# A change to a kernel

A Trainium2 kernel in raw Bass. Each change is traced through the code before it is run; then its result is given, and at the end why.

## The inputs

From the reference program:

~~~python
D_MODEL = 1024
BATCH = 1
SEQ = 512
DEPTH = 2
DEC_BATCH = 8
DEC_SEQ = 8
PAST_LEN = 4096
PAGE_SIZE = 128
N_MIXERS = 2
N_HEADS = 4
DK = D_MODEL // 8
DV = D_MODEL // 4
QK_W = N_HEADS * DK
V_W = N_HEADS * DV
CONV_W = 4
GATE_RANK = 16
GLA_NORMALIZER = 16.0
D_FF = ((8 * D_MODEL // 3 + 255) // 256) * 256
MLSTM_CHUNK = 64
GLA_CHUNK = 32
N_MLSTM = (DEPTH + 1) // 2
N_GLA = DEPTH // 2
EPS = 1e-6
kernel_name = 'hybrid_mlstm_gla_macaron_step'
_drawn_inputs = setup_inputs
def setup_inputs(seed: int = 0) -> dict:
    key = jax.random.key(seed)
    ks = jax.random.split(key, 24)
    nrm = lambda k, shape, s: jax.random.normal(k, shape, jnp.float32) * s
    mlstm_in_w = 2 * QK_W + 2 * V_W + 2 * N_HEADS
    gla_in_w = 2 * QK_W + 2 * V_W + GATE_RANK
    f_bias = jnp.linspace(3.0, 6.0, N_HEADS, dtype=jnp.float32)[None, :] + nrm(ks[15], (N_MLSTM, N_HEADS), 0.01)
    return {
        'x_prompt': nrm(ks[0], (BATCH, SEQ, D_MODEL), 1.0),
        'x_sample': nrm(ks[1], (DEC_BATCH, DEC_SEQ, D_MODEL), 1.0),
        'state_mlstm_C': nrm(ks[2], (N_MLSTM, DEC_BATCH, N_HEADS, DK, DV), 0.5),
        'state_mlstm_n': nrm(ks[3], (N_MLSTM, DEC_BATCH, N_HEADS, DK), 0.5),
        'state_mlstm_m': nrm(ks[4], (N_MLSTM, DEC_BATCH, N_HEADS), 0.5),
        'state_mlstm_conv': nrm(ks[5], (N_MLSTM, DEC_BATCH, CONV_W - 1, 2 * QK_W), 1.0),
        'state_gla_S': nrm(ks[6], (N_GLA, DEC_BATCH, N_HEADS, DK, DV), 0.5),
        'norm_w': 1.0 + nrm(ks[7], (DEPTH, 3, D_MODEL), 0.02),
        'final_norm_w': 1.0 + nrm(ks[8], (D_MODEL,), 0.02),
        'ffn_w_gate': nrm(ks[9], (DEPTH, 2, D_MODEL, D_FF), D_MODEL ** -0.5),
        'ffn_w_up': nrm(ks[10], (DEPTH, 2, D_MODEL, D_FF), D_MODEL ** -0.5),
        'ffn_w_down': nrm(ks[11], (DEPTH, 2, D_FF, D_MODEL), D_FF ** -0.5),
        'mlstm_w_in': nrm(ks[12], (N_MLSTM, D_MODEL, mlstm_in_w), D_MODEL ** -0.5),
        'mlstm_conv_w': nrm(ks[13], (N_MLSTM, CONV_W, 2 * QK_W), CONV_W ** -0.5),
        'mlstm_conv_b': nrm(ks[14], (N_MLSTM, 2 * QK_W), 0.01),
        'mlstm_b_i': nrm(ks[16], (N_MLSTM, N_HEADS), 0.1),
        'mlstm_b_f': f_bias,
        'mlstm_hnorm_w': 1.0 + nrm(ks[17], (N_MLSTM, V_W), 0.02),
        'mlstm_w_out': nrm(ks[18], (N_MLSTM, V_W, D_MODEL), V_W ** -0.5),
        'gla_w_in': nrm(ks[19], (N_GLA, D_MODEL, gla_in_w), D_MODEL ** -0.5),
        'gla_w_a2': nrm(ks[20], (N_GLA, GATE_RANK, QK_W), GATE_RANK ** -0.5),
        'gla_b_a': nrm(ks[21], (N_GLA, QK_W), 0.01),
        'gla_hnorm_w': 1.0 + nrm(ks[22], (N_GLA, V_W), 0.02),
        'gla_w_out': nrm(ks[23], (N_GLA, V_W, D_MODEL), V_W ** -0.5),
    }
def setup_inputs(seed=0):
    import zlib
    import numpy as np
    out = dict(_drawn_inputs(seed))
    spreads = {}
    factors = {'final_norm_w': 2.995, 'mlstm_hnorm_w': 3.27, 'gla_b_a': 8.0, 'gla_hnorm_w': 6.328}
    for name, (base, spread) in spreads.items():
        noise = np.random.default_rng([zlib.crc32(name.encode()), seed]).standard_normal(out[name].shape)
        drawn = base * np.exp(spread * noise) if base else spread * noise
        out[name] = __import__('jax').numpy.asarray(drawn.astype(out[name].dtype))
    for name, factor in factors.items():
        out[name] = (out[name] * factor).astype(out[name].dtype)
    return out
~~~

## The kernel

This version passes the check below. Parts that the changes do not touch are left out, as marked.

~~~python
import concourse.bass as bass
from concourse import mybir
from contextlib import ExitStack
import numpy as np
D_MODEL = 1024
SEQ, DEC_BATCH, DEC_SEQ = 512, 8, 8
N_HEADS, DK, DV = 4, 128, 256
CONV_W = 4
GATE_RANK = 16
GLA_NORMALIZER = 16.0
D_FF = 2816
EPS = 1e-6
P = 128
SAMPLE = DEC_BATCH * DEC_SEQ
TOK = SAMPLE + SEQ
HALF_TOK = TOK // 2
KT_X = D_MODEL // P
GROUPS = ((0, 8), (8, 8), (16, 6))
N_CH = SEQ // P
TT = 1 + N_CH
TILE_AT = [0] + [SAMPLE + P * c for c in range(N_CH)]
# ... lines 22 to 26 left out
QK_SCALE = DK ** -0.5
# ... lines 28 to 34 stand in the diff
        for part in ("a", "mixer", "b"):
            norm = 3 * layer + ("a", "mixer", "b").index(part)
            if part == "mixer":
                for kind, pairs in (("QK", 4), ("MIX", 8), ("OUT", 4)):
                    out.append(dict(kind=kind, pairs=pairs, base=pair, mixer=layer, norm=norm, k=KT_X))
                    pair += pairs
# ... lines 41 to 51 stand in the diff
                out.append(dict(kind="D", pairs=4, base=pair, ffn=ffn, norm=norm, k=k, k0=k0,
                                group=g, hidden=hidden, last=g == len(GROUPS) - 1))
                pair += 4
    return out, pair
PHASES, N_PAIRS = schedule()
# ... lines 57 to 59 left out
    ones = np.ones((P, P), np.float32)
    causal = np.where(s <= t, 0.0, NEG).astype(np.float32)
    same = (s // DEC_SEQ == t // DEC_SEQ) & (s <= t)
# ... lines 63 to 73 left out
C_ID, C_ONE, C_CAUSAL, C_CAUSAL_S = 0, P, 2 * P, 3 * P
# ... lines 75 to 79 left out
GATES = F_AT + N_HEADS
G_LOW = KT_X * GATES
# ... lines 82 to 88 left out
UNIT = KT_X // 2 * P
GU = 4 * UNIT
RAW_LOW = KT_X * P
RAW_UP = RAW_LOW + TOK
# ... lines 93 to 97 left out
def program(nc, io):
# ... lines 99 to 101 left out
    with ctx:
        def sb(name, shape, dt=f32):
            return ctx.enter_context(nc.sbuf_tensor(name, shape, dt))
        def sem(name):
            return ctx.enter_context(nc.semaphore(name))
        x = sb("x", [P, KT_X, TOK])
        inner = ExitStack()
        xn_hi, xn_lo = sb("xn_hi", [P, KT_X, TOK], f32r), sb("xn_lo", [P, KT_X, TOK], f32r)
# ... lines 110 to 116 left out
        th_hi = inner.enter_context(nc.sbuf_tensor("th_hi", [P, 4, 4, HALF_TOK], f32r))
# ... lines 118 to 120 left out
        rstd = sb("rstd", [P, TOK])
        rstd_tok = sb("rstd_tok", [P, TT])
        norm_w = sb("norm_w", [P, N_NORMS, KT_X])
# ... lines 124 to 126 left out
        conv_w = inner.enter_context(nc.sbuf_tensor("conv_w", [P, KT_X, CONV_W + 1], f32))
# ... lines 128 to 147 left out
        th_lo = inner.enter_context(nc.sbuf_tensor("th_lo", [P, 4, 4, HALF_TOK], f32r))
# ... lines 149 to 153 left out
        k_hl = sb("k_hl", [P, DK], f32r)
# ... lines 155 to 161 stand in the diff
        def bc(i):
            return raw[:, i, RAW_LOW:RAW_UP]
        ident, ones = cst[:, C_ID:C_ID + P], cst[:, C_ONE:C_ONE + P]
# ... lines 165 to 170 left out
        def T(i):
            return scratch[:, i, :]
        def T2(i):
            return scratch[:, i:i + 2, :]
        def cut2(ap):
            return ap.rearrange("p (c n) -> p c n", c=2)
# ... lines 177 to 180 left out
        def bcast_mid(ap, n):
            return ap.unsqueeze(1).to_broadcast([ap.shape[0], n, ap.shape[1]])
# ... lines 183 to 202 left out
        def half_of(ap, c):
            return ap[..., c * HALF_TOK:(c + 1) * HALF_TOK]
# ... lines 205 to 211 left out
        W12_AT, W11_AT, S3_AT, S1_AT, W22_AT = 0, UNIT, RAW_UP - UNIT, RAW_UP, RAW_UP + UNIT
        def raw_unit(half, at):
            return raw[:, half, at:at + UNIT]
# ... lines 215 to 228 stand in the diff
        U2_COPY, U4_COPY = T(3)[:, FIRST], T(3)[:, SECOND]
        PIECES = ((0, CUT), (CUT, TOK))
        raw_full = [sem(f"raw_full{s}") for s in range(4)]
        sums_full = [sem(f"sums_full{half}") for half in range(2)]
        x_in = [sem(f"x_in{i}") for i in range(4)]
        norm_in, const_in, state_in, state_out, out_done = (sem(n) for n in (
            "norm_in", "const_in", "state_in", "state_out", "out_done"))
# ... lines 236 to 244 stand in the diff
            "xn_hi_done", "sq_done", "xn_ready", "ssq_done", "var_ready", "rstd_ready"))
# ... lines 246 to 262 left out
        zero_done, keys_b_done, hsq_sum, vs_hi_done, vs_lo_done, pool_chain = (
            sem(n) for n in ("zero_done", "keys_b_done", "hsq_sum", "vs_hi_done", "vs_lo_done", "pool_chain"))
# ... lines 265 to 269 left out
        N_CONST = len(io["small"]) - 1
        CONST_ALL = 16 * N_CONST
        block = ctx.enter_context(nc.Block())
        @block.sync
        def _(sp):
# ... lines 275 to 287 left out
            def load(ph, i, s, first=False):
                n = 2 * ph["base"] + 4 * i + s
                if not first:
                    sp.wait_ge(lo_done, n - 3)
                sp.dma_start(raw_slot(s, ph["k"] * P),
                             block_source(ph, i, s).rearrange("o p n -> p (o n)")).then_inc(raw_full[s], 16)
# ... lines 294 to 375 left out
            for j, ph in enumerate(PHASES):
                if ph["kind"] == "MIX":
                    (mlstm_loads if ph["mixer"] == 0 else gla_loads)(ph["base"])
# ... lines 379 to 390 stand in the diff
            for c in range(2):
# ... lines 392 to 397 left out
        def _(pe):
# ... lines 399 to 409 left out
            def feature_block(slot, bank, ks, src, k_all):
# ... lines 411 to 415 left out
                                        k == 0, k == k_all - 1)
# ... lines 417 to 423 stand in the diff
                for blk in range(2):
                    slot = 2 * half + blk
                    pe.wait_ge(lo_done, 2 * pair + blk + 1)
                    for cs in ((0,), (1,)) if by_bank and blk == 1 else ((0, 1),):
                        for k in range(ph["k"]):
# ... lines 429 to 434 stand in the diff
                            ws = slice(at * P, (at + 1) * P)
# ... lines 436 to 438 left out
            def seven_pair(ph, i, half):
# ... lines 440 to 451 left out
                def x_tiles(pick, c):
# ... lines 453 to 462 stand in the diff
                product(U_S3, b + 3, t_tiles(2), True).then_inc(product_done, 1)
                pe.wait_ge(unit_lo, 4 * w + 2)
# ... lines 465 to 476 left out
            def token_sums(norm):
                pe.wait_ge(ssq_done, 4 * (norm + 1))
                if norm == 0:
                    pe.wait_ge(const_in, CONST_ALL)
                for j in range(3):
# ... lines 482 to 487 stand in the diff
                    for half in range(2):
# ... lines 489 to 506 stand in the diff
                    ins = nc.tensor.matmul(ps[:, bank, c * P:(c + 1) * P], left[:, ts], right[:, ts],
# ... lines 508 to 919 left out
            def last_down(ph):
# ... lines 921 to 947 left out
                for j in range(2, 8):
                    pe.wait_ge(psum_free, base + j - 2)
                    piece(j, range(ph["k"])).then_inc(pe_done, 1)
# ... lines 951 to 957 stand in the diff
                elif ph["kind"] == "QK":
# ... lines 959 to 966 left out
        def _(act):
            chain = [0]
            def own(ins):
                chain[0] += 1
                ins.then_inc(act_chain, 1)
                act.wait_ge(act_chain, chain[0])
# ... lines 973 to 991 left out
            def weights_high(ph, i, half):
                pair = ph["base"] + 2 * i + half
                act.wait_ge(pe_done, pair - 1)
# ... lines 995 to 1004 stand in the diff
            def seven_start(ph, i, half):
                w = ph["seven"] + 2 * i + half
                act.wait_ge(product_done, 6 * w + 1)
                product_copy(ps[:, 4 * half, FIRST], half)
                unit_high(half, U_S1, raw_unit(half, S1_AT)).then_inc(unit_hi, 1)
            def seven_rest(j, ph, i, half, last):
                w = ph["seven"] + 2 * i + half
                act.wait_ge(product_done, 6 * w + 2)
                unit_high(half, U_W22, raw_unit(half, W22_AT)).then_inc(hi_done, 1)
                if not last:
# ... lines 1015 to 1049 stand in the diff
            def squares(norm, pp):
                if pp >= 2:
                    act.wait_ge(ssq_done, 4 * norm + pp - 1)
                nc.scalar.activation(T2(5) if pp == 0 else T2(3), x[:, 2 * pp:2 * pp + 2, :], ACT.Square)\
                    .then_inc(sq_done, 1)
# ... lines 1055 to 1060 stand in the diff
                act.wait_ge(tg_ready, q + 1)
                nc.scalar.activation(T(0), T(0), ACT.Silu).then_inc(silu_done, 1)
                if between:
                    between()
                act.wait_ge(h_ready, q + 1)
                nc.scalar.activation(h_hi[:, bass.ds(m, 1), :].rearrange("p o t -> p (o t)"), T(2), ACT.Copy)\
                    .then_inc(hh_done, 1)
            def u_even(ph, pp):
                act.wait_ge(ssq_done, 4 * ph["norm"] + 3)
                if pp >= 2:
# ... lines 1071 to 1076 stand in the diff
                    .then_inc(u_hi_done, 1)
            def g_phase(j, ph):
                n = ph["pairs"] // 2
                def seven_half(i, half, last=False):
                    seven_rest(j, ph, i, half, last)
                    seven_rows(ph, i, half, last)
                if ph["group"]:
                    seven_start(ph, 0, 0)
# ... lines 1085 to 1096 stand in the diff
                    split_next(j, 1, 0)
# ... lines 1098 to 1111 left out
            def d_phase(j, ph):
                for pp in range(4):
                    if pp == 3 and not ph["last"]:
                        weights_high(PHASES[j + 1], 0, 0)
# ... lines 1116 to 1131 stand in the diff
                nc.scalar.activation(two(dst[0:n, :]), ps[0:n, 4:6, 0:HALF_TOK], ACT.Copy).then_inc(gates_copied, 1)
# ... lines 1133 to 1306 left out
            def gla_mix(j, ph):
# ... lines 1308 to 1340 left out
                split_at(9)
# ... lines 1342 to 1355 stand in the diff
                    act.wait_ge(pe_done, base)
# ... lines 1357 to 1377 left out
                half_root(0)
# ... lines 1379 to 1385 stand in the diff
                act.wait_ge(x_in[pp], 16)
# ... lines 1387 to 1397 left out
            for j, ph in enumerate(PHASES):
# ... lines 1399 to 1402 left out
                else:
                    act_phases[ph["kind"]](j, ph)
# ... lines 1405 to 1426 stand in the diff
                    weight_sums(1)
# ... lines 1428 to 1452 left out
        def _(dve):
            V = nc.vector
            chain = [0]
            def own(ins):
                chain[0] += 1
                ins.then_inc(dve_chain, 1)
                dve.wait_ge(dve_chain, chain[0])
# ... lines 1460 to 1466 left out
            def split_next(j, i, half):
# ... lines 1468 to 1473 left out
                else:
# ... lines 1475 to 1490 stand in the diff
                w = ph["seven"] + 2 * i + half
                dve.wait_ge(unit_hi, 4 * w + 1)
# ... lines 1493 to 1495 left out
            def rows_scale(ph, i, half):
                m, b = 2 * i + half, 4 * half
                dve.wait_ge(pe_done, ph["base"] + m + 1)
                V.tensor_tensor(cut2(T(0)), ps[:, b:b + 2, FIRST], cut2(rstd[:, :]), ALU.mult).then_inc(gate_ready, 1)
# ... lines 1500 to 1515 stand in the diff
                dve.wait_ge(hh_done, ph["hidden"] + m + 1)
                hh = h_hi[:, bass.ds(m, 1), :].rearrange("p o t -> p (o t)").bitcast(f32)
                V.tensor_tensor(h_lo[:, bass.ds(m, 1), :].rearrange("p o t -> p (o t)"), T(2), hh, ALU.subtract)\
                    .then_inc(hl_ready, 1)
# ... lines 1520 to 1533 stand in the diff
                    rows_low(ph, *before)
# ... lines 1535 to 1547 left out
                dve.wait_ge(copy_done, 3 * w + 3)
                V.tensor_tensor(ps[:, b + 3, FIRST], ps[:, b + 3, FIRST], U4_COPY, ALU.add).then_inc(part_ready, 1)
# ... lines 1550 to 1569 stand in the diff
                dve.wait_ge(u_sum, n + 1)
                dve.wait_ge(u_hi_done, n + 1)
                if pp == 0 and ph["ffn"] % 2:
                    dve.wait_ge(state_out, 32 * N_HEADS * (ph["ffn"] // 2 + 1))
# ... lines 1574 to 1601 stand in the diff
                                       xn_hi[:, m, :].bitcast(f32), ALU.mult, ALU.subtract).then_inc(xn_ready, 1)
            def add_squares(norm, pp):
                dve.wait_ge(sq_done, 4 * norm + pp + 1)
                if pp:
                    if pp > 1:
                        dve.wait_ge(ssq_done, 4 * norm + pp - 1)
                    V.tensor_tensor(T2(5), T2(5), T2(3), ALU.add).then_inc(ssq_done, 1)
                if pp == 3:
                    dve.wait_ge(ssq_done, 4 * norm + 3)
                    V.tensor_tensor(T(5), T(5), T(6), ALU.add).then_inc(ssq_done, 1)
# ... lines 1612 to 1615 left out
            def norm_rstd(n):
                norm_variance()
                dve.wait_ge(rstd_ready, n + 1)
            def evac_g(ph, i, half):
                m = 2 * i + half
                q = ph["plain"] + m
                pair = ph["base"] + m
# ... lines 1623 to 1630 stand in the diff
                dve.wait_ge(hh_done, ph["hidden"] + m + 1)
                hh = h_hi[:, bass.ds(m, 1), :].rearrange("p o t -> p (o t)").bitcast(f32)
                V.tensor_tensor(h_lo[:, bass.ds(m, 1), :].rearrange("p o t -> p (o t)"), T(2), hh, ALU.subtract)\
                    .then_inc(hl_ready, 1)
            def g_phase(j, ph):
                n = ph["pairs"] // 2
                if ph["group"]:
                    seven_pair(j, ph, 0, 0, None, False)
                    seven_pair(j, ph, 0, 1, (0, 0), False)
# ... lines 1640 to 1645 stand in the diff
                        if m < 4:
# ... lines 1647 to 1650 left out
                        if m == 4:
# ... lines 1652 to 1664 stand in the diff
                dve.wait_ge(pe_done, ph["base"] + pp + 1)
                b = 4 * (pp % 2)
                xs = x[:, 2 * pp:2 * pp + 2, :].rearrange("p m (c n) -> p (m c) n", c=2)
                ins = V.scalar_tensor_tensor(xs, ps[:, b:b + 4, 0:HALF_TOK], scale, xs, ALU.mult, ALU.add)
# ... lines 1669 to 1691 stand in the diff
                return V.scalar_tensor_tensor(out, z, 0.0, t, ALU.min, ALU.subtract)
# ... lines 1693 to 2000 left out
            def gla_mix(j, ph):
# ... lines 2002 to 2111 left out
                take_sample_updates(1, 3, 0, 4)
# ... lines 2113 to 2126 stand in the diff
                    for blk in range(2):
                        slot = 2 * (pp % 2) + blk
                        dve.wait_ge(hi_done, 2 * (base + pp) + blk + 1)
                        V.tensor_tensor(late_weights(xn_lo, pp, blk, n), raw_slot(slot, n),
                                        late_weights(xn_hi, pp, blk, n).bitcast(f32), ALU.subtract).then_inc(lo_done, 1)
                def half_add(i):
# ... lines 2133 to 2139 stand in the diff
                    dve.wait_ge(sq_done, 4 * (N_NORMS - 1) + i + 1)
# ... lines 2141 to 2177 left out
            for pp in range(4):
# ... lines 2179 to 2186 stand in the diff
            add_squares(0, 3)
# ... lines 2188 to 2215 left out
    gate, up = (tiles(a[n]).reshape(-1, P, KT_X // 2, 2, P) for n in ("ffn_w_gate", "ffn_w_up"))
# ... lines 2217 to 2255 left out
    for group in (arrays, small):
# ... lines 2257 to 2277 left out
~~~

## The check

Each version is built for the chip and then run in the instruction-level simulator with its race detector on. The run must end, and the outputs must be finite and agree with the reference within bounds. A version can fail by a data race, a semaphore race, a deadlock, NaN or inf, wrong values, a read of memory that it has not written, or a refusal by the build. The simulator fills memory that was never written with NaN and refuses most reads of bytes that still belong to an earlier tile.

## Change 1, to the kernel above

~~~diff
--- before.py
+++ after.py
@@ -28,7 +28,7 @@
 D_MAX = 1e12
 N_NORMS = 7
 SSQ_LAST = 4 * (N_NORMS - 1)
-SEVEN_FROM = 5
+PLAIN = (5, 1, 1, 1)
 def schedule():
     out, pair, hidden, seven, by_half = [], 0, 0, 0, [0, 0]
     for layer in range(2):
@@ -41,11 +41,10 @@
                 continue
             ffn = 2 * layer + (part == "b")
             for g, (k0, k) in enumerate(GROUPS):
-                skip = 0 if g else SEVEN_FROM
+                skip = 0 if g else PLAIN[ffn]
                 skipped = [(skip + 1 - half) // 2 for half in range(2)]
                 out.append(dict(kind="G", pairs=k, base=pair, ffn=ffn, norm=norm, k=KT_X, k0=k0,
-                                group=g, hidden=hidden, seven=seven - skip, plain=SEVEN_FROM * ffn,
-                                scaled=(GROUPS[0][1] - SEVEN_FROM) * ffn - SEVEN_FROM, skip=skip,
+                                group=g, hidden=hidden, seven=seven - skip, plain=sum(PLAIN[:ffn]), skip=skip,
                                 by_half=[by_half[half] - skipped[half] for half in range(2)]))
                 pair, hidden, seven = pair + k, hidden + k, seven + k - skip
                 by_half = [by_half[half] + k // 2 - skipped[half] for half in range(2)]
@@ -155,7 +154,7 @@
         k_tok_b = sb("k_tok_b", [P, DEC_BATCH, DK], f32r)
         vs_hi, vs_lo = sb("vs_hi", [P, DV], f32r), sb("vs_lo", [P, DV], f32r)
         ps = ctx.enter_context(nc.psum_tensor("ps", [P, 8, 512], f32))
-        neg_w = sb("neg_w", [P, 4, KT_X // 2])
+        eps = sb("eps", [P, 1])
         def raw_slot(slot, n=KT_X * P):
             at = RAW_UP if slot % 2 else 0
             return raw[:, slot // 2, at:at + n]
@@ -215,14 +214,14 @@
         def s2(half):
             return T(8 + half)[:, 0:UNIT]
         def s4(half):
-            return T(6 + half)[:, 0:UNIT]
+            return T(7 - half)[:, 0:UNIT]
         U_W12, U_W11, U_S2, U_S3, U_S1, U_S4, U_W22 = 0, 1, 2, 3, 1, 2, 3
         def weight_at(kind, blk, k):
             if kind == "G":
                 return k // 2 + KT_X // 2 * (k % 2 if blk else 1 - k % 2)
             return k
         def sums_at(ph, i, half):
-            return 16 * (ph["by_half"][half] + i + 1)
+            return 4 * (ph["by_half"][half] + i)
         def step(i, half):
             return (i, 1) if half == 0 else (i + 1, 0)
         FIRST, SECOND = slice(0, HALF_TOK), slice(HALF_TOK, TOK)
@@ -236,9 +235,9 @@
         hi_done, lo_done, pe_done, psum_free = (sem(n) for n in ("hi_done", "lo_done", "pe_done", "psum_free"))
         tg_ready, silu_done, h_ready, hh_done, hl_ready = (sem(n) for n in (
             "tg_ready", "silu_done", "h_ready", "hh_done", "hl_ready"))
-        sum_ready, unit_hi, unit_lo, product_done, copy_done, part_ready, gate_done = (sem(n) for n in (
-            "sum_ready", "unit_hi", "unit_lo", "product_done", "copy_done", "part_ready", "gate_done"))
-        t_ready, t_hi_done, t_lo_done = (sem(n) for n in ("t_ready", "t_hi_done", "t_lo_done"))
+        unit_hi, unit_lo, product_done, copy_done, part_ready, gate_done = (sem(n) for n in (
+            "unit_hi", "unit_lo", "product_done", "copy_done", "part_ready", "gate_done"))
+        feed_done = sem("feed_done")
         even_ready, u_sum, u_hi_done, u_lo_done, gate_ready, up_ready = (sem(n) for n in (
             "even_ready", "u_sum", "u_hi_done", "u_lo_done", "gate_ready", "up_ready"))
         xn_hi_done, sq_done, xn_ready, ssq_done, var_ready, rstd_ready = (sem(n) for n in (
@@ -379,12 +378,7 @@
                     continue
                 if ph["kind"] == "OUT":
                     continue
-                if ph["kind"] == "G" and ph["group"] == 0:
-                    for m in range(2 if j == 0 else 0, ph["pairs"]):
-                        for blk in range(2):
-                            load(ph, m // 2, 2 * (m % 2) + blk)
-                    continue
-                with sp.Fori(0, ph["pairs"] // 2) as i:
+                with sp.Fori(1 if j == 0 else 0, ph["pairs"] // 2) as i:
                     for half in range(2):
                         for blk in range(2):
                             load(ph, i, 2 * half + blk)
@@ -417,7 +411,7 @@
                 return ins
             XN = (lambda k: xn_hi[:, k, :], lambda k: xn_lo[:, k, :])
             Y = (lambda k: h_lo[:, k, :], lambda k: h_hi[:, k // 2 + N_HEADS * (k % 2), :])
-            def feature_pair(ph, i, half, by_bank=False):
+            def feature_pair(ph, i, half, by_bank=False, first_norm=False):
                 pair = ph["base"] + 2 * i + half
                 xh, xl = (h_hi, h_lo) if ph["kind"] == "D" else (xn_hi, xn_lo)
                 waits = src_waits(ph) if half == 0 else []
@@ -429,6 +423,8 @@
                             for kk, s, v in waits:
                                 if blk == 0 and kk == k:
                                     pe.wait_ge(s, v)
+                            if first_norm and blk == 1 and k == (KT_X // 2 if ph["ffn"] else KT_X - 1):
+                                feed_sums(ph["norm"])
                             out = [(ps[:, 4 * half + 2 * blk + c, 0:HALF_TOK],
                                     slice(c * HALF_TOK, (c + 1) * HALF_TOK)) for c in cs]
                             at = weight_at(ph["kind"], blk, k)
@@ -453,10 +449,7 @@
                     return lambda k: (half_of(pick(xn_hi, k), c), half_of(pick(xn_lo, k), c))
                 def t_tiles(t):
                     return lambda k: (th_hi[:, t, k, :], th_lo[:, t, k, :])
-                if ph["group"]:
-                    pe.wait_ge(t_lo_done, 8 * (ph["ffn"] + 1))
-                else:
-                    pe.wait_ge(u_lo_done, 4 * (ph["ffn"] + 1))
+                pe.wait_ge(u_lo_done, 4 * (ph["ffn"] + 1))
                 pe.wait_ge(lo_done, 2 * pair + 1)
                 product(U_W11, b + 1, x_tiles(even, 0), True).then_inc(product_done, 1)
                 pe.wait_ge(unit_lo, 4 * w + 1)
@@ -482,6 +475,13 @@
                     ins = nc.tensor.matmul(ps[:, j, HALF_TOK:HALF_TOK + 192], ones, T(5)[:, 192 * j:192 * (j + 1)],
                                            start=True, stop=True)
                 return ins
+            def feed_sums(norm):
+                pe.wait_ge(ssq_done, 4 * (norm + 1))
+                if norm == 0:
+                    pe.wait_ge(const_in, CONST_ALL)
+                for c in range(2):
+                    ins = nc.tensor.matmul(ps[:, 5 + 2 * c, FIRST], ones, half_of(T(5), c), start=True, stop=True)
+                ins.then_inc(feed_done, 1)
             def phase(ph):
                 consumer = ph["kind"] == "G" and ph["group"] == 0
                 def iteration(i, first_norm=False, bank_wait=True, by_bank=(), seven=()):
@@ -489,18 +489,26 @@
                         pair = ph["base"] + 2 * i + half
                         if bank_wait:
                             pe.wait_ge(psum_free, pair - 1)
-                        ins = seven_pair(ph, i, half) if half in seven else feature_pair(ph, i, half, half in by_bank)
+                        if half in seven:
+                            ins = seven_pair(ph, i, half)
+                        else:
+                            ins = feature_pair(ph, i, half, half in by_bank, first_norm and half == 0)
+                        ins.then_inc(pe_done, 1)
                         if first_norm and half == 0:
-                            ins = token_sums(ph["norm"])
-                        ins.then_inc(pe_done, 1)
-                if consumer:
+                            pe.wait_ge(var_ready, ph["norm"] + 1)
+                if consumer and ph["skip"] > 1:
                     iteration(0, first_norm=True, bank_wait=ph["base"] > 0, by_bank=(1,))
                     iteration(1)
                     iteration(2, seven=(1,))
                     iteration(3, seven=(0, 1))
+                elif consumer:
+                    iteration(0, first_norm=True, seven=(1,))
+                    with pe.Fori(1, ph["pairs"] // 2) as i:
+                        iteration(i, seven=(0, 1))
                 else:
                     with pe.Fori(0, ph["pairs"] // 2) as i:
-                        iteration(i, seven=(0, 1) if ph["kind"] == "G" else ())
+                        iteration(i, by_bank=(0,) if ph["kind"] == "D" else (),
+                                  seven=(0, 1) if ph["kind"] == "G" else ())
             def pairwise(bank, bank_s, left, right):
                 for c in range(N_CH):
                     ts = slice(SAMPLE + c * P, SAMPLE + (c + 1) * P)
@@ -951,7 +959,7 @@
                     if j == 4:
                         sums(0)
                 sums(1)
-            pe.wait_ge(zero_done, 1)
+            pe.wait_ge(zero_done, 2)
             for ph in PHASES:
                 if ph["base"] + ph["pairs"] == N_PAIRS:
                     last_down(ph)
@@ -995,10 +1003,10 @@
                 act.wait_ge(raw_full[2 * half], 8 * (pair - half) + 16)
                 nc.scalar.activation(w_hi[:, 2 * half, :], raw_w(half), ACT.Copy).then_inc(hi_done, 1)
             def sums_high(ph, i, half):
-                w = ph["seven"] + 2 * i + half
-                act.wait_ge(sums_full[half], sums_at(ph, i, half))
+                at = sums_at(ph, i, half)
+                act.wait_ge(sums_full[half], at + 1)
                 unit_high(half, U_S3, raw_unit(half, S3_AT)).then_inc(unit_hi, 1)
-                act.wait_ge(sum_ready, 2 * w + 1)
+                act.wait_ge(sums_full[half], at + 3)
                 unit_high(half, U_S2, s2(half)).then_inc(unit_hi, 1)
             def product_copy(dst, half):
                 return nc.scalar.activation(dst, ps[:, 4 * half + 1, FIRST], ACT.Copy).then_inc(copy_done, 1)
@@ -1015,35 +1023,24 @@
                     weights_high(ph, *step(i, half))
                 act.wait_ge(product_done, 6 * w + 3)
                 product_copy(U2_COPY, half)
-                act.wait_ge(sum_ready, 2 * w + 2)
+                act.wait_ge(sums_full[half], sums_at(ph, i, half) + 4)
                 unit_high(half, U_S4, s4(half)).then_inc(unit_hi, 1)
-                if not last:
-                    sums_high(ph, *step(i, half))
                 act.wait_ge(product_done, 6 * w + 5)
                 product_copy(U4_COPY, half)
                 if last:
                     split(PHASES[j + 1], 0, 0)
+                else:
+                    sums_high(ph, *step(i, half))
             def seven_rows(ph, i, half, last):
                 m = 2 * i + half
-                w, pair, b = ph["seven"] + m, ph["base"] + m, 4 * half
-                if ph["group"]:
-                    act.wait_ge(pe_done, pair + 1)
-                    nc.scalar.activation(cut2(T(0)), ps[:, b:b + 2, FIRST], ACT.Silu).then_inc(gate_done, 1)
-                else:
-                    act.wait_ge(gate_ready, ph["scaled"] + m + 1)
-                    nc.scalar.activation(T(0), T(0), ACT.Silu).then_inc(gate_done, 1)
+                w, pair = ph["seven"] + m, ph["base"] + m
+                act.wait_ge(gate_ready, w + 1)
+                nc.scalar.activation(T(0), T(0), ACT.Silu).then_inc(gate_done, 1)
                 if not last:
                     seven_start(ph, *step(i, half))
                 act.wait_ge(psum_free, pair + 1)
                 nc.scalar.activation(h_hi[:, bass.ds(m, 1), :].rearrange("p o t -> p (o t)"), T(2), ACT.Copy)\
                     .then_inc(hh_done, 1)
-            def t_high(ph, pp):
-                n = 8 * ph["ffn"] + 2 * pp
-                act.wait_ge(t_ready, n + 1)
-                nc.scalar.activation(xn_hi[:, 2 * pp:2 * pp + 2, :], T2(3), ACT.Copy).then_inc(t_hi_done, 1)
-                act.wait_ge(t_ready, n + 2)
-                nc.scalar.activation(th_hi[:, :, pp, :], T2(5).rearrange("p a (c n) -> p (a c) n", c=2), ACT.Copy)\
-                    .then_inc(t_hi_done, 1)
             def xn_high(norm, m):
                 nc.scalar.activation(xn_hi[:, m, :], x[:, m, :], ACT.Copy, scale=norm_w[:, norm, m:m + 1])\
                     .then_inc(xn_hi_done, 1)
@@ -1055,6 +1052,13 @@
             def norm_root(n):
                 act.wait_ge(var_ready, n + 1)
                 nc.scalar.activation(rstd[:, :], T(7), ACT.Sqrt).then_inc(rstd_ready, 1)
+            def feed_log(ph):
+                act.wait_ge(feed_done, ph["ffn"] + 1)
+                nc.scalar.activation(cut2(T(7)), ps[:, 5:8:2, FIRST], ACT.Ln, bias=eps[:, :], scale=1.0 / D_MODEL)\
+                    .then_inc(var_ready, 1)
+            def feed_root(n):
+                act.wait_ge(var_ready, n + 1)
+                nc.scalar.activation(rstd[:, :], T(7), ACT.Exp, scale=-0.5).then_inc(rstd_ready, 1)
             def evac_g(ph, i, half, between=None):
                 m = 2 * i + half
                 q = ph["plain"] + m
@@ -1071,6 +1075,14 @@
                     act.wait_ge(u_sum, 4 * ph["ffn"] + pp - 1)
                 nc.scalar.activation(T(3 + pp % 2), x[:, 2 * pp, :], ACT.Copy,
                                      scale=norm_w[:, ph["norm"], 2 * pp:2 * pp + 1]).then_inc(even_ready, 1)
+            def early_even(ph, pp):
+                n = 4 * ph["ffn"] + pp
+                if pp:
+                    act.wait_ge(u_sum, n)
+                nc.scalar.activation(T(2), x[:, 2 * pp, :], ACT.Copy,
+                                     scale=norm_w[:, ph["norm"], 2 * pp:2 * pp + 1]).then_inc(even_ready, 1)
+            def feeds(j):
+                return j + 1 < len(PHASES) and PHASES[j + 1]["kind"] == "G" and PHASES[j + 1]["skip"] == 1
             def u_high(ph, pp):
                 act.wait_ge(u_sum, 4 * ph["ffn"] + pp + 1)
                 nc.scalar.activation(th_hi[:, :, pp, :], T2(0).rearrange("p a (c n) -> p (a c) n", c=2), ACT.Copy)\
@@ -1085,12 +1097,24 @@
                     with act.Fori(0, n - 1) as i:
                         seven_half(i, 0)
                         seven_half(i, 1)
+                elif ph["skip"] == 1:
+                    u_high(ph, 3)
+                    weights_high(ph, 0, 1)
+                    sums_high(ph, 0, 1)
+                    feed_log(ph)
+                    feed_root(ph["norm"])
+                    evac_g(ph, 0, 0, lambda: seven_start(ph, 0, 1))
+                    seven_half(0, 1)
+                    with act.Fori(1, n - 1) as i:
+                        seven_half(i, 0)
+                        seven_half(i, 1)
                 else:
                     split_next(j, 0, 0)
                     u_even(ph, 0)
                     u_even(ph, 1)
                     u_high(ph, 0)
-                    norm_root(ph["norm"])
+                    feed_log(ph)
+                    feed_root(ph["norm"])
                     evac_g(ph, 0, 0)
                     split_next(j, 0, 1)
                     evac_g(ph, 0, 1)
@@ -1116,16 +1140,19 @@
                         sums_high(PHASES[j + 1], 0, 0)
                     else:
                         split_next(j, pp // 2, pp % 2)
-                    if ph["group"] == 0:
-                        for n in ((0, 1), (2,), (3,), ())[pp]:
-                            t_high(ph, n)
                     if ph["last"]:
-                        norm = ph["norm"] + 1
-                        act.wait_ge(psum_free, ph["base"] + pp + 1)
-                        if norm < N_NORMS - 1:
-                            xn_high(norm, 2 * pp)
-                            xn_high(norm, 2 * pp + 1)
-                        squares(norm, pp)
+                        x_ready(j, ph, pp)
+            def x_ready(j, ph, pp):
+                norm = ph["norm"] + 1
+                if pp and feeds(j):
+                    u_high(PHASES[j + 1], pp - 1)
+                act.wait_ge(psum_free, ph["base"] + pp + 1)
+                if norm < N_NORMS - 1:
+                    xn_high(norm, 2 * pp)
+                    xn_high(norm, 2 * pp + 1)
+                squares(norm, pp)
+                if feeds(j):
+                    early_even(PHASES[j + 1], pp)
             def gates_copy(mixer):
                 act.wait_ge(gates_done, mixer + 1)
                 n, dst = (GATES, T(8)) if mixer == 0 else (GATE_RANK, T(2))
@@ -1342,14 +1369,10 @@
                 root(1, 3)
                 high(1, 3)
             def mix_out(j, ph):
-                norm = ph["norm"] + 1
                 for pp in range(4):
                     if pp:
                         split_next(j, pp // 2, pp % 2)
-                    act.wait_ge(psum_free, ph["base"] + pp + 1)
-                    xn_high(norm, 2 * pp)
-                    xn_high(norm, 2 * pp + 1)
-                    squares(norm, pp)
+                    x_ready(j, ph, pp)
             def last_down(j, ph):
                 base, n = ph["base"], ph["k"] * P
                 def late_split(pp):
@@ -1379,7 +1402,7 @@
                 for i in range(5, 8):
                     half_squares(i)
                 half_root(1)
-            act.wait_ge(zero_done, 1)
+            act.wait_ge(zero_done, 2)
             nc.scalar.activation(rstd[SAMPLE:P, 0:1], vs_lo[SAMPLE:P, 0:1].bitcast(f32), ACT.Copy)
             act.wait_ge(norm_in, 16)
             for pp in range(4):
@@ -1405,22 +1428,34 @@
         @block.gpsimd
         def _(pool):
             G = nc.gpsimd
+            G.memset(eps[:, :], EPS).then_inc(zero_done, 1)
             G.memset(vs_lo[SAMPLE:P, :].bitcast(f32), 0.0).then_inc(zero_done, 1)
+            def pair_sums(ph, m):
+                i, half, pair, w = m // 2, m % 2, ph["base"] + m, ph["seven"] + m
+                at = sums_at(ph, i, half)
+                def total(k, out, a, b, op):
+                    G.tensor_tensor(out, a, b, op).then_inc(sums_full[half], 1)
+                    pool.wait_ge(sums_full[half], at + k)
+                pool.wait_ge(raw_full[2 * half], 8 * (pair - half) + 16)
+                pool.wait_ge(raw_full[2 * half + 1], 8 * (pair - half) + 16)
+                total(1, raw_unit(half, S3_AT), raw_unit(half, W11_AT), raw_unit(half, S1_AT), ALU.subtract)
+                total(2, raw_unit(half, S1_AT), raw_unit(half, S1_AT), raw_unit(half, W22_AT), ALU.add)
+                total(3, s2(half), raw_unit(half, S1_AT), raw_unit(half, W11_AT), ALU.subtract)
+                if w > 1:
+                    pool.wait_ge(unit_lo, 4 * (w - 1))
+                if ph["group"] == 0 and half == 0:
+                    pool.wait_ge(rstd_ready, ph["norm"] + 1)
+                total(4, s4(half), raw_unit(half, W12_AT), s2(half), ALU.subtract)
             def weight_sums(ffn):
-                for ph in PHASES:
+                for j, ph in enumerate(PHASES):
                     if ph["kind"] != "G" or ph["ffn"] != ffn:
                         continue
+                    if ph["group"] == 0 and ffn:
+                        pool.wait_ge(psum_free, PHASES[j - 1]["base"] + 1)
+                    if ph["group"] == 0:
+                        pool.wait_ge(ssq_done, 4 * (ph["norm"] + 1))
                     for m in range(ph["skip"], ph["pairs"]):
-                        i, half, pair = m // 2, m % 2, ph["base"] + m
-                        pool.wait_ge(raw_full[2 * half + 1], 8 * (pair - half) + 16)
-                        if ph["group"] == 0:
-                            pool.wait_ge(rstd_ready, ph["norm"] + 1)
-                        pool.wait_ge(raw_full[2 * half], 8 * (pair - half) + 16)
-                        G.tensor_tensor(raw_unit(half, S3_AT), raw_unit(half, W11_AT), raw_unit(half, S1_AT), ALU.add)\
-                            .then_inc(sums_full[half], 8)
-                        pool.wait_ge(sums_full[half], sums_at(ph, i, half) - 8)
-                        G.tensor_tensor(raw_unit(half, S1_AT), raw_unit(half, S1_AT), raw_unit(half, W22_AT), ALU.add)\
-                            .then_inc(sums_full[half], 8)
+                        pair_sums(ph, m)
             weight_sums(0)
             for u in range(2 * N_HEADS):
                 if u == N_HEADS:
@@ -1475,16 +1510,9 @@
                     split(ph, i + 1, 0)
             def unit_low(half, u, src):
                 return V.tensor_tensor(unit(w_lo, half, u), src, unit(w_hi, half, u).bitcast(f32), ALU.subtract)
-            def sum_2(ph, i, half):
-                pair = ph["base"] + 2 * i + half
-                dve.wait_ge(raw_full[2 * half], 8 * (pair - half) + 16)
-                dve.wait_ge(sums_full[half], sums_at(ph, i, half))
-                V.tensor_tensor(s2(half), raw_unit(half, S1_AT), raw_unit(half, W11_AT), ALU.add).then_inc(sum_ready, 1)
-            def sum_4(ph, i, half):
-                dve.wait_ge(sum_ready, 2 * (ph["seven"] + 2 * i + half) + 1)
-                V.tensor_tensor(s4(half), raw_unit(half, W12_AT), s2(half), ALU.add).then_inc(sum_ready, 1)
             def weights_low(ph, i, half):
                 dve.wait_ge(hi_done, 2 * (ph["base"] + 2 * i + half) + 1)
+                dve.wait_ge(sums_full[half], sums_at(ph, i, half) + 4)
                 V.tensor_tensor(w_lo[:, 2 * half, :], raw_w(half), w_hi[:, 2 * half, :].bitcast(f32), ALU.subtract)\
                     .then_inc(lo_done, 1)
             def sums_low(ph, i, half):
@@ -1500,16 +1528,10 @@
                 dve.wait_ge(part_ready, 2 * (ph["seven"] + m) + 2)
                 V.tensor_tensor(cut2(T(1)), ps[:, b + 2:b + 4, FIRST], cut2(rstd[:, :]), ALU.mult).then_inc(up_ready, 1)
             def rows_product(ph, i, half):
-                m, b = 2 * i + half, 4 * half
-                w = ph["seven"] + m
+                w = ph["seven"] + 2 * i + half
                 dve.wait_ge(gate_done, w + 1)
-                if ph["group"]:
-                    dve.wait_ge(part_ready, 2 * w + 2)
-                    up = ps[:, b + 2:b + 4, FIRST]
-                else:
-                    dve.wait_ge(up_ready, ph["scaled"] + m + 1)
-                    up = cut2(T(1))
-                V.tensor_tensor(cut2(T(2)), cut2(T(0)), up, ALU.mult).then_inc(psum_free, 1)
+                dve.wait_ge(up_ready, w + 1)
+                V.tensor_tensor(T(2), T(0), T(1), ALU.mult).then_inc(psum_free, 1)
             def rows_low(ph, i, half):
                 m = 2 * i + half
                 dve.wait_ge(psum_free, ph["base"] + m + 1)
@@ -1520,14 +1542,9 @@
             def seven_pair(j, ph, i, half, before, last):
                 pair, w, b = ph["base"] + 2 * i + half, ph["seven"] + 2 * i + half, 4 * half
                 after = step(i, half)
-                if before and ph["group"] == 0:
+                if before:
                     rows_scale(ph, *before)
-                if not last:
-                    sum_2(ph, *after)
-                if before:
                     rows_product(ph, *before)
-                if not last:
-                    sum_4(ph, *after)
                 dve.wait_ge(unit_hi, 4 * w + 3)
                 unit_low(half, U_S1, raw_unit(half, S1_AT)).then_inc(unit_lo, 1)
                 if before:
@@ -1550,20 +1567,18 @@
                 if last:
                     split(PHASES[j + 1], 0, 0, (1,))
             def sums_early(ph, i, half):
-                sum_2(ph, i, half)
-                sum_4(ph, i, half)
                 weights_low(ph, i, half)
                 sums_low(ph, i, half)
             def u_sums(ph, pp):
                 n = 4 * ph["ffn"] + pp
-                even, odd, w_odd = T(3 + pp % 2), x[:, 2 * pp + 1, :], norm_w[:, ph["norm"], 2 * pp + 1:2 * pp + 2]
-                minus = neg_w[:, ph["ffn"], pp:pp + 1]
+                even = T(3 + pp % 2) if ph["skip"] > 1 else T(2)
+                odd, w_odd = x[:, 2 * pp + 1, :], norm_w[:, ph["norm"], 2 * pp + 1:2 * pp + 2]
                 dve.wait_ge(even_ready, n + 1)
-                own(V.tensor_tensor(T(0)[:, FIRST], even[:, FIRST], even[:, SECOND], ALU.subtract))
+                own(V.tensor_tensor(T(0)[:, FIRST], even[:, SECOND], even[:, FIRST], ALU.subtract))
                 V.scalar_tensor_tensor(T(1)[:, FIRST], odd[:, SECOND], w_odd, even[:, SECOND], ALU.mult, ALU.subtract)
-                own(V.scalar_tensor_tensor(T(0)[:, SECOND], odd[:, SECOND], minus, T(0)[:, FIRST], ALU.mult,
+                own(V.scalar_tensor_tensor(T(0)[:, SECOND], odd[:, SECOND], w_odd, T(0)[:, FIRST], ALU.mult,
                                            ALU.subtract))
-                V.scalar_tensor_tensor(T(1)[:, SECOND], odd[:, FIRST], minus, T(0)[:, SECOND], ALU.mult,
+                V.scalar_tensor_tensor(T(1)[:, SECOND], odd[:, FIRST], w_odd, T(0)[:, SECOND], ALU.mult,
                                        ALU.subtract).then_inc(u_sum, 1)
             def u_low(ph, pp):
                 n = 4 * ph["ffn"] + pp
@@ -1574,28 +1589,8 @@
                 V.tensor_tensor(th_lo[:, :, pp, :], T2(0).rearrange("p a (c n) -> p (a c) n", c=2),
                                 th_hi[:, :, pp, :].bitcast(f32), ALU.subtract).then_inc(u_lo_done, 1)
                 dve.wait_ge(u_lo_done, n + 1)
-            def t_sums(ph, pp):
-                n = 8 * ph["ffn"] + 2 * pp
-                xs = slice(2 * pp, 2 * pp + 2)
-                even, odd = T(3), T(4)
-                if pp:
-                    dve.wait_ge(t_lo_done, n)
-                own(V.tensor_tensor(T2(3), xn_hi[:, xs, :].bitcast(f32), xn_lo[:, xs, :].bitcast(f32), ALU.add))
-                V.tensor_tensor(T2(3), T2(3), bcast_mid(rstd[:, :], 2), ALU.mult).then_inc(t_ready, 1)
-                dve.wait_ge(t_ready, n + 1)
-                own(V.tensor_tensor(T(5)[:, FIRST], even[:, FIRST], even[:, SECOND], ALU.subtract))
-                V.tensor_tensor(T(6)[:, FIRST], odd[:, SECOND], even[:, SECOND], ALU.subtract)
-                own(V.scalar_tensor_tensor(T(5)[:, SECOND], odd[:, SECOND], -1.0, T(5)[:, FIRST], ALU.mult,
-                                           ALU.subtract))
-                V.scalar_tensor_tensor(T(6)[:, SECOND], odd[:, FIRST], -1.0, T(5)[:, SECOND], ALU.mult,
-                                       ALU.subtract).then_inc(t_ready, 1)
-                dve.wait_ge(t_hi_done, n + 1)
-                V.tensor_tensor(xn_lo[:, xs, :], T2(3), xn_hi[:, xs, :].bitcast(f32), ALU.subtract)\
-                    .then_inc(t_lo_done, 1)
-                dve.wait_ge(t_ready, n + 2)
-                dve.wait_ge(t_hi_done, n + 2)
-                V.tensor_tensor(th_lo[:, :, pp, :], T2(5).rearrange("p a (c n) -> p (a c) n", c=2),
-                                th_hi[:, :, pp, :].bitcast(f32), ALU.subtract).then_inc(t_lo_done, 1)
+            def feeds(j):
+                return j + 1 < len(PHASES) and PHASES[j + 1]["kind"] == "G" and PHASES[j + 1]["skip"] == 1
             def xn_low(norm, m):
                 dve.wait_ge(xn_hi_done, KT_X * norm + m + 1)
                 V.scalar_tensor_tensor(xn_lo[:, m, :], x[:, m, :], norm_w[:, norm, m:m + 1],
@@ -1623,8 +1618,8 @@
                 b = 4 * half
                 V.tensor_tensor(cut2(T(0)), ps[:, b:b + 2, 0:HALF_TOK], cut2(rstd[:, :]), ALU.mult)\
                     .then_inc(tg_ready, 1)
-                V.scalar_tensor_tensor(cut2(T(1)), ps[:, b + 2:b + 4, 0:HALF_TOK], -1.0, cut2(rstd[:, :]), ALU.mult,
-                                       ALU.mult).then_inc(psum_free, 1)
+                V.tensor_tensor(cut2(T(1)), ps[:, b + 2:b + 4, 0:HALF_TOK], cut2(rstd[:, :]), ALU.mult)\
+                    .then_inc(psum_free, 1)
                 dve.wait_ge(psum_free, pair + 1)
                 dve.wait_ge(silu_done, q + 1)
                 V.tensor_tensor(T(2), T(0), T(1), ALU.mult).then_inc(h_ready, 1)
@@ -1640,6 +1635,16 @@
                     with dve.Fori(1, n - 1) as i:
                         seven_pair(j, ph, i, 0, (i - 1, 1), False)
                         seven_pair(j, ph, i, 1, (i, 0), False)
+                elif ph["skip"] == 1:
+                    u_low(ph, 3)
+                    sums_early(ph, 0, 1)
+                    dve.wait_ge(pe_done, ph["base"] + 1)
+                    dve.wait_ge(rstd_ready, ph["norm"] + 1)
+                    evac_g(ph, 0, 0)
+                    seven_pair(j, ph, 0, 1, None, False)
+                    with dve.Fori(1, n - 1) as i:
+                        seven_pair(j, ph, i, 0, (i - 1, 1), False)
+                        seven_pair(j, ph, i, 1, (i, 0), False)
                 else:
                     for m, sums in enumerate((0, None, 1, 2, 3)):
                         i, half = m // 2, m % 2
@@ -1652,13 +1657,12 @@
                             sums_early(ph, 2, 1)
                         dve.wait_ge(pe_done, ph["base"] + m + 1)
                         if m == 0:
-                            norm_rstd(ph["norm"])
+                            dve.wait_ge(rstd_ready, ph["norm"] + 1)
                         evac_g(ph, i, half)
                     seven_pair(j, ph, 2, 1, None, False)
                 seven_pair(j, ph, n - 1, 0, (n - 2, 1), False)
                 seven_pair(j, ph, n - 1, 1, (n - 1, 0), True)
-                if ph["group"] == 0:
-                    rows_scale(ph, n - 1, 1)
+                rows_scale(ph, n - 1, 1)
                 rows_product(ph, n - 1, 1)
                 rows_low(ph, n - 1, 1)
             def add_to_x(ph, pp, scale, final):
@@ -1669,23 +1673,25 @@
                 ins.then_inc(psum_free, 1)
                 if final:
                     dve.wait_ge(psum_free, ph["base"] + pp + 1)
+            def x_ready(j, ph, pp):
+                norm = ph["norm"] + 1
+                if norm < N_NORMS - 1:
+                    xn_low(norm, 2 * pp)
+                    xn_low(norm, 2 * pp + 1)
+                add_squares(norm, pp)
+                if feeds(j):
+                    if pp:
+                        u_low(PHASES[j + 1], pp - 1)
+                    u_sums(PHASES[j + 1], pp)
             def d_phase(j, ph):
                 for pp in range(4):
                     if pp == 3 and not ph["last"]:
-                        after = PHASES[j + 1], 0, 0
-                        sums_early(*after)
+                        sums_early(PHASES[j + 1], 0, 0)
                     else:
                         split_next(j, pp // 2, pp % 2)
-                    if ph["group"] == 0:
-                        for n in ((0, 1), (2,), (3,), ())[pp]:
-                            t_sums(ph, n)
-                    add_to_x(ph, pp, -0.5, final=ph["last"])
+                    add_to_x(ph, pp, 0.5, final=ph["last"])
                     if ph["last"]:
-                        norm = ph["norm"] + 1
-                        if norm < N_NORMS - 1:
-                            xn_low(norm, 2 * pp)
-                            xn_low(norm, 2 * pp + 1)
-                        add_squares(norm, pp)
+                        x_ready(j, ph, pp)
             def log_sigmoid_in(z, t):
                 return V.scalar_tensor_tensor(t, z, -1.0, z, ALU.mult, ALU.min)
             def log_sigmoid_out(out, z, t):
@@ -2113,14 +2119,11 @@
                 low(1, 3)
                 take_sample_updates(1, 3, 1, 6)
             def mix_out(j, ph):
-                norm = ph["norm"] + 1
                 for pp in range(4):
                     if pp:
                         split_next(j, pp // 2, pp % 2)
                     add_to_x(ph, pp, 1.0, final=True)
-                    xn_low(norm, 2 * pp)
-                    xn_low(norm, 2 * pp + 1)
-                    add_squares(norm, pp)
+                    x_ready(j, ph, pp)
             def last_down(j, ph):
                 base, n = ph["base"], ph["k"] * P
                 def late_split(pp):
@@ -2133,7 +2136,7 @@
                     c, pp, bank = i // 4, i % 4, 2 * (i % 3)
                     dve.wait_ge(pe_done, base + i + 1)
                     xs = half_of(x[:, 2 * pp:2 * pp + 2, :], c)
-                    V.scalar_tensor_tensor(xs, ps[:, bank:bank + 2, 0:HALF_TOK], -0.5, xs, ALU.mult, ALU.add)\
+                    V.scalar_tensor_tensor(xs, ps[:, bank:bank + 2, 0:HALF_TOK], 0.5, xs, ALU.mult, ALU.add)\
                         .then_inc(psum_free, 1)
                 def half_sum(i):
                     c, pp = i // 4, i % 4
@@ -2179,8 +2182,6 @@
                 xn_low(0, 2 * pp)
                 xn_low(0, 2 * pp + 1)
                 if pp == 0:
-                    for ffn, norm in enumerate((0, 2, 3, 5)):
-                        V.tensor_scalar(neg_w[:, ffn, :], norm_w[:, norm, 1::2], -1.0, None, ALU.mult)
                     split(PHASES[0], 0, 0)
                 elif pp > 1:
                     add_squares(0, pp - 1)
~~~

### Trace

1. Hunks in order.
- `SEVEN_FROM` becomes `PLAIN = (5, 1, 1, 1)`; `skip`, `plain` are per ffn; `scaled` goes.
- `neg_w` gives way to `eps` [P,1].
- `s4(half)`: T(6+half) becomes T(7-half). `sums_at` counts 4 per pair, at the pair's start.
- `sum_ready`, `t_*` semaphores go; `feed_done` comes.
- SP: group 0 of G now loads in `Fori` too, from 1 for j == 0.
- PE: `feed_sums` (banks 5, 7) inside pair 0; `u_lo_done` for all groups; `var_ready` wait after pair 0; new consumer branch; `by_bank=(0,)` for D; `zero_done` 2.
- ACT: `sums_full` waits, `sums_high` moved, `t_high` gone, `feed_log`/`feed_root`, `early_even` into T(2), `x_ready`, skip == 1 branch.
- Pool: `eps` memset, `pair_sums` with four sums.
- DVE: `sum_2`, `sum_4`, `t_sums` gone; signs flipped; `weights_low` waits for `sums_full`; `rows_scale` in all groups; skip == 1 branch; `x_ready`.

2. `zero_done`. Two Pool memsets add 1 each; the printed PE and ACT waits ask for 2, so `eps` is written before `feed_log` reads it. Any other waiter is left out.

3. Counts. ffn 0 group 0: skip 5, skipped [3,2], `by_half` [-3,-2]. m=5 (i=2, half 1): at 0; m=6 (i=3, half 0): at 0; m=7: at 4. Running count becomes [1,2]; group 1 m=0: at 4, matching four increments on half 0. ffn 1: skip 1, skipped [1,0]; running [8,9], `by_half` [7,9]; m=1: at 36, m=2: 4*(7+1)=32. ffn 0 had half 0: 1+4+3=8 pairs, half 1: 2+4+3=9. Both agree. `plain` 0,5,6,7 matches the `evac_g` calls. `gate_ready` now rises once per seven pair, so `w + 1` fits.

4. `sums_full` increments: each `total` is followed by `pool.wait_ge(sums_full[half], at + k)`, so values 1..4 name one instruction each. ACT waits at+1 (S3), at+3 (s2), at+4 (s4): the right writers.

5. Raw reuse. The load waits on `lo_done`. `weights_low` now waits at+4, so slot 2*half is reloaded only after Pool read W11 and W12. The odd slot's `lo_done` comes in lines left out (1535 to 1547).

6. s2 overwrite. Pool writes s2(half) for w after the raw loads of that pair, which wait `lo_done` n-3, the lows of pair w-2. On DVE `sums_low` of w-2 follows `weights_low`; the second block's low of w-2 comes later in `seven_pair`, after `sums_low`. `pool.wait_ge(raw_full[2 * half + 1], ...)` carries that order.

7. s4 overwrite. `unit_lo >= 4*(w-1)` means all four unit lows of w-2, including S4, finished; closed. s4(0)=T(7) holds the log: the `rstd_ready` wait for group 0, half 0 closes it. s4(1)=T(6): `ssq_done >= 4*(norm+1)` closes it at group 0. Group 1 m=0 uses T(8), T(7), m=1 T(9), T(6); `t_sums` no longer writes T(5), T(6). In the last D, `squares` pp=0 writes T2(5) after `psum_free`, which follows PE's use of the last S4 unit. T(8) as mLSTM gate buffer: Pool waits `psum_free` of the OUT phase and `ssq_done`, both after the mixer.

8. `feed_sums` banks. Pair 0 writes banks 0..3; banks 5, 7 belong to half 1. For ffn 0 nothing earlier used them. For ffn > 0, PE waited `psum_free >= base - 1` only, while the previous phase's pair pp=3 (banks 4..7) frees at `base`. `pe.wait_ge(ssq_done, 4*(norm+1))` closes it: `add_squares(norm,3)` follows `add_to_x(..., final=True)`, which waits `psum_free` base. Pair 1 writes banks 4..7 after `var_ready >= norm + 1`, raised by `feed_log`'s read. Mixer norms still raise `var_ready` through `norm_variance` (left out); order 0 log, 1 mixer, 2 log gives norm+1.

9. `feed_log` writes T(7): earlier readers are S4 lows or mixer code, all before `ssq_done`, which reaches ACT through `feed_done`. `feed_root` writes `rstd`; last readers precede likewise. rstd = exp(-0.5 ln(ssq/1024+eps)); Ln and Exp are ScalarE functions, bias a pointer operand. The old DVE step after `rstd_ready` is not printed as a reciprocal; `norm_rstd` ends at the wait, so `norm_variance` evidently inverts before Sqrt. Same value.

10. Progress, skip == 1. PE pair 0 needs xn, lows, `ssq_done`; ACT runs `u_high(3)`, `weights_high(0,1)` (`pe_done >= base`, from the previous phase), `sums_high(0,1)` (Pool at+1, at+3; Pool needs `ssq_done` and the pair's raw loads, which need pair base-1's lows), then `feed_log`. DVE `sums_early(0,1)` needs at+4: half 1, `unit_lo >= 4*(w-1)` already met. No `rstd_ready` wait there, so no cycle. `weights_high(0,1)` writes w_hi slot 2 while pair 0 uses slots 0,1. `split(ph,0,0)` came from `split_next` at pp=3.

11. Steady state. DVE `weights_low(after)` for w+1 needs Pool total 4 of w+1: `unit_lo >= 4w`, from pair w-1, done. Pool's raw for w+1 needs lows of w-1, done. ACT waits at+4 of w before S4: earlier still. For ffn 0, m=6 needs `rstd_ready` 1, long met.

12. T(0), T(1), T(2) in `x_ready`. In a D phase, ACT `early_even` pp=0 writes T(2); last reader `rows_low` of the previous G precedes DVE's `add_to_x`, and ACT waited `psum_free` base+1. Was that read complete? `rows_low` raises `hl_ready`, which PE's D pair consumes (`src_waits`, left out) before `pe_done`. pp>0 waits `u_sum n`, raised by the last `u_sums` op; the T(2) readers are ops 1 and 2, and `own` on op 3 follows them in DVE's FIFO. `u_sums(pp)` overwrites T(0), T(1) after `u_low(pp-1)`, which waits `u_hi_done` and its own `u_lo_done`. `evac_g(0,0)` writes T(0) after `u_low(3)`, T(2) after `u_sum`. `th_hi` written at pp=1 after the previous seven products: ACT waited `psum_free`. ACT's `u_high(ph,0)` has no `state_out` wait, but pp=1 follows `psum_free` of OUT; `th_hi` aliasing is left out, and only `th_lo` carries that wait.

13. ACT order: `u_high(pp-1)` needs `u_sum` from DVE `x_ready(pp-1)`, which needs `even_ready` from ACT pp-1. DVE `u_low(pp-1)` sits in pp, after `split_next` of pp, issued by ACT before `x_ready`. No cycle. The final D: `feeds` is false.

14. Signs. With e, o halves: T1=e2-e1, T3=o2-e2, T2=o2-T1, T4=o1-T2: Winograd's form up to labels. Weights: S3=W11-S1raw, S1=W21+W22, S2=S1-W11, S4=W12-S2: the standard form. Before, T1, T2, T4 were -(e2-e1), -o2+(e2-e1)... = -T2, and -o1+T2 = -T4, with up weights negated by the host layout: S3=W11+W21', `-1.0` on up, `-0.5` on down. The printed host line 2216 is unchanged in context, and lines 2217 to 2255 are left out. Old: S3=W11+R, S1=R+W22raw, S2=S1+W11, S4=W12+S2, and `evac_g` multiplied up by -1. Had the host negated up, -1 would give +up and -0.5 would be wrong; so up arrives unnegated, old h=-silu*up, and -0.5 restored it. Old sums with + correspond to treating -up: S2old = S1+W11 matches A21,A22 sign flipped relative to A11 with T negated. The new all-positive form is the standard one for unnegated weights.

15. Forecast. No fault follows from the printed lines. The riskiest access is `feed_sums` into banks 5 and 7, closed by the `ssq_done` wait before and `var_ready` after; next is T(7) shared by log and s4(0), closed by `rstd_ready`. A race through left-out lines remains possible. A pass is expected.

Verdict before the run: it passes the check (chance of passing: 62 in 100).

### Result

The version failed with a data race.

~~~text
RaceCondition: Serialization hazard (Pool instruction with Q7 core 4 writing SBUF partitions 64-79 then Pool instruction with Q7 core 0 writing SBUF partitions 64-79): the earlier instruction is Pool instruction #5 and engine Pool is only synchronized with Pool instructions through #4 when the current instruction issues; two Q7 cores both reading, or both writing, the same 16 SBUF partitions at the same time can corrupt data and hang the Pool engine (seen on trn2 hardware). Make the Pool engine wait for the earlier instruction's completion before it issues the current one.
Earlier instruction:
I-16059 :  PL Memset out=[dt.float32@eps_set:[[1, 128], [1, 1]]] mode=Const constant=897988541  update:S[zero_done]++1
Current instruction:
I-16060 :  PL Memset out=[dt.float32@vs_lo_set+16384:[[256, 64], [1, 256]]] mode=Const constant=0  update:S[zero_done]++1
~~~

## Trying a fix

The message names two Pool instructions. The earlier, #5, is the new memset of `eps` on all 128 partitions, so Q7 core 4 writes partitions 64-79. The current one is the memset of `vs_lo[SAMPLE:P, :]`; `SAMPLE` is 64, its cores are counted from partition 64, and core 0 writes partitions 64-79. When it issues, Pool is synchronized only through #4. Both increment `zero_done`, but no wait stands between them. The added line `G.memset(eps[:, :], EPS)` set this off; step 2 looked only at readers on PE and ACT. Different bytes do not help, since the hazard is over the same 16 partitions. One repair is to make Pool wait for the first memset, as the message asks. A wait for `zero_done` at 1, between the two, supplies it and keeps every count. The new `pair_sums` already waits after each of its sums, and its first sum waits for `ssq_done`, which follows the printed ACT wait for 2.

~~~diff
--- before.py
+++ after.py
@@ -1430,4 +1430,5 @@
             G = nc.gpsimd
             G.memset(eps[:, :], EPS).then_inc(zero_done, 1)
+            pool.wait_ge(zero_done, 1)
             G.memset(vs_lo[SAMPLE:P, :].bitcast(f32), 0.0).then_inc(zero_done, 1)
             def pair_sums(ph, m):
~~~

Pool now issues the `vs_lo` memset only after all cores finish `eps`. Only that first memset can bring `zero_done` to 1, and the second increment is ordered after the wait, so the wait is neither circular nor ambiguous; the waits for 2 are unchanged. The patch adds no memory. The remaining risk is a second fault hidden by this early stop, in scratch reuse, bank use or the sign changes that touch left-out lines. A pass is more likely than not. Chance of passing: 72 in 100.

The patched version passed the check.

The run confirms that one Pool wait between the two memsets removes the reported hazard, and it showed no second fault; the patched version was not run on a chip. The patch cures the fault: the second memset now issues after the first completes. It gives up only the overlap of the two memsets, and keeps every other part of the change.

## Why change 1 failed

The deciding rule comes from the message, and the Trainium skill, "GPSIMD Engine Reference", bears it out: consecutive Pool instructions are no barrier between cores. In the kernel before the change the `vs_lo` memset came first in the Pool block, with no printed Pool write ahead of it. On a chip, whether the two cores meet depends on timing; the message reports corrupted data and a hung engine as seen on trn2 hardware.

The trace in hindsight. Step 2 is true as far as it goes: "Two Pool memsets add 1 each; the printed PE and ACT waits ask for 2". But it checked only the consumers on other engines and did not ask whether two Pool writes to different tensors need an order between them. The hunk shows the answer's parts: `eps` starts at partition 0, `vs_lo[SAMPLE:P, :]` at a later one, and `total` in the same hunk waits after every sum.

Step 9 overreached: "`norm_variance` evidently inverts before Sqrt" guesses at a body that is left out. Step 14 contradicted itself on the old signs: it first has "up weights negated by the host layout" and then, from the `-1.0` and the `-0.5`, concludes that "up arrives unnegated". The patched version keeps the new signs and passes. The counts of step 3 recount correctly. Step 15's "No fault follows from the printed lines" was false, since both memsets stand side by side in the printed hunk; it placed the remaining risk in "left-out lines".

To carry over. When a change adds a Pool instruction next to another, compare their partition ranges even if the tensors differ. The Q7 cores are counted from each operand's start partition. Where different cores would work on the same 16 partitions, whether both instructions write, both read, or the later reads what the earlier wrote, Pool must have waited for the earlier instruction's completion before it issues the later one.
